# A change to a kernel

A Trainium2 kernel in Tile for eight cores. Each change is traced through the code before it is run; then its result is given, and at the end why.

## The inputs

From the reference program:

~~~python
D_MODEL = 1024
BATCH = 1
SEQ = 256
DEPTH = 2
EPS = 1e-6
POOL_WINDOWS = (2, 4, 8, 16)
N_POOL_GROUPS = len(POOL_WINDOWS)
POOL_GROUP_DIM = D_MODEL // N_POOL_GROUPS
HEAD_DIM = 64
HEADS_PER_GROUP = D_MODEL // HEAD_DIM
DILATED_PATTERNS = ((128, 1), (512, 4), (2048, 16))
N_ATT_GROUPS = len(DILATED_PATTERNS)
N_HEADS_TOTAL = N_ATT_GROUPS * HEADS_PER_GROUP
Q_WIDTH = N_HEADS_TOTAL * HEAD_DIM
KV_WIDTH = 2 * Q_WIDTH
MERGED_WIDTH = HEADS_PER_GROUP * HEAD_DIM
QBLK = 128
NEG_INF = -1e30
N_BUCKETS = 32
MAX_EXACT = N_BUCKETS // 2
MAX_DISTANCE = 2048
D_FF_DENSE = ((8 * D_MODEL // 3 + 255) // 256) * 256
N_EXPERTS = 8
TOP_K = 2
D_FF_EXPERT = 7 * D_MODEL // 2
MOE_BLOCK = 256
N_A_LAYERS = DEPTH // 2
N_B_LAYERS = DEPTH - N_A_LAYERS
N_DENSE = (DEPTH + 1) // 2
N_MOE = DEPTH // 2
kernel_name = "yoco_pool_dilated_moe_hybrid"
_drawn_inputs = setup_float32
def setup_float32(seed: int = 0) -> dict:
    key = jax.random.key(0)
    ks = jax.random.split(key, 20)
    def nrm(k, shape, fan_in):
        return jax.random.normal(k, shape, jnp.float32) * (fan_in ** -0.5)
    def gain(k, shape):
        return 1.0 + 0.05 * jax.random.normal(k, shape, jnp.float32)
    return {
        "x": jax.random.normal(ks[0], (BATCH, SEQ, D_MODEL), jnp.float32),
        "a_norm": gain(ks[1], (N_A_LAYERS, D_MODEL)),
        "a_proj": nrm(ks[2], (N_A_LAYERS, N_POOL_GROUPS, POOL_GROUP_DIM, POOL_GROUP_DIM), POOL_GROUP_DIM),
        "a_scale": gain(ks[3], (N_A_LAYERS, D_MODEL)),
        "kv_norm": gain(ks[4], (D_MODEL,)),
        "w_kv": nrm(ks[5], (D_MODEL, KV_WIDTH), D_MODEL),
        "b_norm": gain(ks[6], (N_B_LAYERS, D_MODEL)),
        "w_q": nrm(ks[7], (N_B_LAYERS, D_MODEL, Q_WIDTH), D_MODEL),
        "w_o": nrm(ks[8], (N_B_LAYERS, MERGED_WIDTH, D_MODEL), MERGED_WIDTH),
        "rel_bias": 0.5 * jax.random.normal(ks[9], (N_BUCKETS, N_HEADS_TOTAL), jnp.float32),
        "ffn_norm": gain(ks[10], (DEPTH, D_MODEL)),
        "dense_w_gate": nrm(ks[11], (N_DENSE, D_MODEL, D_FF_DENSE), D_MODEL),
        "dense_w_up": nrm(ks[12], (N_DENSE, D_MODEL, D_FF_DENSE), D_MODEL),
        "dense_w_down": nrm(ks[13], (N_DENSE, D_FF_DENSE, D_MODEL), D_FF_DENSE),
        "moe_router": nrm(ks[14], (N_MOE, D_MODEL, N_EXPERTS), D_MODEL),
        "moe_w_gate": nrm(ks[15], (N_MOE, N_EXPERTS, D_MODEL, D_FF_EXPERT), D_MODEL),
        "moe_w_up": nrm(ks[16], (N_MOE, N_EXPERTS, D_MODEL, D_FF_EXPERT), D_MODEL),
        "moe_w_down": nrm(ks[17], (N_MOE, N_EXPERTS, D_FF_EXPERT, D_MODEL), D_FF_EXPERT),
        "final_norm": gain(ks[18], (D_MODEL,)),
    }
def setup_float32(seed=0):
    import zlib
    import numpy as np
    out = dict(_drawn_inputs(seed))
    spreads = {}
    factors = {'b_norm': 3.869}
    for name, (base, spread) in spreads.items():
        noise = np.random.default_rng([zlib.crc32(name.encode()), seed]).standard_normal(out[name].shape)
        drawn = base * np.exp(spread * noise) if base else spread * noise
        out[name] = __import__('jax').numpy.asarray(drawn.astype(out[name].dtype))
    for name, factor in factors.items():
        out[name] = (out[name] * factor).astype(out[name].dtype)
    return out
def setup_inputs():
    return {k: jnp.asarray(v).astype(jnp.bfloat16) for k, v in setup_float32(0).items()}
~~~

## The kernel

This version passes the check below. Parts that the changes do not touch are left out, as marked.

~~~python
import math
import numpy as np
import concourse.bass as bass
import concourse.tile as tile
from concourse import mybir
F32 = mybir.dt.float32
BF16 = mybir.dt.bfloat16
F16 = mybir.dt.float16
ACT = mybir.ActivationFunctionType
ALU = mybir.AluOpType
AX = mybir.AxisListType
NCORES = 8
D = 1024
S = 256
EPS = 1e-6
WINDOWS = (2, 4, 8, 16)
NEG = -1e30
FD = 352
FTS = ((0, 128), (128, 128), (256, 96))
FE = 3584
NF = 28
GROUPS = [list(range(8))]
ALL8 = ("core_a", "core_b", "hbm")
def input_shard_spec():
    return {
        "w_o": (None, ALL8, None),
        "dense_w_gate": (None, None, ALL8),
        "dense_w_up": (None, None, ALL8),
        "dense_w_down": (None, ALL8, None),
        "moe_w_gate": (None, ALL8, None, None),
        "moe_w_up": (None, ALL8, None, None),
        "moe_w_down": (None, ALL8, None, None),
    }
def _bf16(a):
    import ml_dtypes
    return np.ascontiguousarray(a).astype(ml_dtypes.bfloat16)
def _bucket(n):
    nf = np.maximum(n, 1).astype(np.float32)
    large = 16 + (np.log(nf / np.float32(16)) / np.float32(math.log(2048 / 16)) * np.float32(16)).astype(np.int32)
    large = np.minimum(large, 31)
    return np.where(n < 16, n, large)
C_ID, C_J, C_UT, C_SEL = 0, 128, 256, 384
NCST = 448
BAND_W = 272
def _constants():
    p = np.arange(128)
    cst = np.zeros((128, NCST), np.float32)
# ... lines 48 to 72 left out
def kernel(tc, ins, outs):
    nc = tc.nc
    V, A, PE, G, SP = nc.vector, nc.scalar, nc.tensor, nc.gpsimd, nc.sync
    out = outs[0]
    pid = nc.partition_id()
# ... lines 78 to 81 left out
    tev_d = nc.dram_tensor("tev_scratch", [2, 3, 384], BF16)
    CAP = 84
    EXTRA = (256 - CAP) // 2
    SYNC = mybir.DependencyInfo(mybir.DependencyClass.Sync, mybir.DependencyReason.DATA)
    import contextlib
    with contextlib.ExitStack() as es:
        wpool = es.enter_context(tc.sbuf_pool(name="wpool", bufs=1))
        pers = es.enter_context(tc.sbuf_pool(name="pers", bufs=1))
        psum = es.enter_context(tc.psum_pool(name="ps", bufs=6))
        psr = es.enter_context(tc.psum_pool(name="psr", bufs=1))
        def bank(dt=F32):
            if dt is F32:
                return psum.tile([128, 512], F32, tag="b", name="b")
            return psum.tile([128, 1024], F16, tag="b", name="bh")
        mg = [wpool.tile([128, 8, 512], BF16, name=f"mg{i}") for i in range(7)]
        mu = [wpool.tile([128, 8, 512], BF16, name=f"mu{i}") for i in range(6)]
        early = wpool.tile([128, 4096], BF16, name="early", tag="mu6")
        cst = pers.tile([128, NCST], F16, name="cst")
        ident = cst[:, C_ID:C_ID + 128]
        gbc = pers.tile([32, 1024], BF16, name="gbc", tag="gbc")
        nhalf = pers.tile([128, 8], F32, name="nhalf")
        gains = pers.tile([128, 5, 8], F32, name="gains")
        resid = [psr.tile([32, 512], F32, name=f"resid{h}") for h in range(2)]
        rt32 = pers.tile([128, 8, 8], F32, name="rt32")
        V.memset(nhalf[:], -0.5)
        invw = pers.tile([128, 8], F32, name="invw")
        for g in range(4):
            V.memset(invw[:, 2 * g:2 * g + 2], 1.0 / WINDOWS[g])
        zz = pers.tile([128, 512], BF16, name="zz")
        V.memset(zz[:], 0.0)
        ones = pers.tile([128, 128], F16, name="ones")
        V.memset(ones[:], 1.0)
        iota = pers.tile([128, 256], F16, name="iota")
        heavy = []
        def weight_dma(out, in_, depth=4):
            ins_ = SP.dma_start(out=out, in_=in_)
            if len(heavy) >= depth:
                tc.add_manual_dep(ins_.ins, heavy[-depth].ins.name, SYNC, reason="bounded backlog")
            heavy.append(ins_)
        def rstd(ss, n, name, pool):
            ms = pool.tile([ss.shape[0], n], F32, name=name + "_ms")
            V.scalar_tensor_tensor(ms[:], ss[:, :, 0], EPS, ss[:, :, 1], ALU.add, ALU.add)
            r = pool.tile([ss.shape[0], n], F32, name=name + "_r")
            G.tensor_tensor(r[:], ms[:], nhalf[0:ss.shape[0], 0:n], ALU.pow)
            return r
        def exchange_partials(part, recv):
            with tc.collective(replica_groups=GROUPS, shared_outs=[recv[:]], sems=1) as cc:
                inc = cc.remote_dma_broadcast_einops(
                    recv[:], part[:], remote_sem=cc.sems[0], rearrange="R (S p) t f -> S (R p) t f")
                cc.wait_inc(cc.sems[0], inc, acquire=[recv[:]])
        def gather_rows(src, dst):
            with tc.collective(replica_groups=GROUPS, shared_outs=[dst[:]], sems=1) as cc:
                inc = cc.remote_dma_broadcast_einops(
                    dst[:], src[:], remote_sem=cc.sems[0], repeat="R (t p) f -> S (R p) t f",
                    sizes={"t": 2, "p": 16})
                cc.wait_inc(cc.sems[0], inc, acquire=[dst[:]])
        def add_received(recv):
            for hf in range(2):
                for t in range(2):
                    mm = PE.matmul(resid[hf][:], lhsT=cst[:, C_SEL + 32 * t:C_SEL + 32 * t + 32],
                                   rhs=recv[:, t, hf * 512:(hf + 1) * 512], start=False, stop=(t == 1),
                                   skip_group_check=True)
            return mm
        def square_sums(ss, pool):
            sq = pool.tile([32, 2, 512], BF16, name="rsq", tag="y")
            for hf in range(2):
                A.activation(sq[:, hf, :], resid[hf][:], ACT.Square, scale=1.0 / 32, accum_out=ss[:, 0, hf:hf + 1])
        def keep_warm(n, after=None):
            with (tc.issue_after(after.ins) if after is not None else contextlib.nullcontext()):
                wb = bank()
                for _ in range(n):
                    PE.matmul(wb[:], lhsT=zz[:, 0:128], rhs=zz[:], start=True, stop=True)
        def buf_e(name):
            return pers.tile([128, 2, 1024], F16, name=name, tag="E4")
        def buf_f(name, dt=F16):
            return pers.tile([128, 2, 1024], dt, name=name, tag="F4")
        with tc.sbuf_pool(name="front", bufs=1) as fr:
            wq = fr.tile([128, 8, 3, 128], BF16, name="wq")
            wk = fr.tile([128, 8, 3, 128], BF16, name="wk")
            wv = fr.tile([128, 8, 3, 128], BF16, name="wv")
            sa_cm = tc.sbuf_pool(name="sa", bufs=1)
            sa = sa_cm.__enter__()
            warm = sa.tile([128, 1], F32, name="warm")
            A.activation(warm[:], nhalf[:, 0:1], ACT.Square)
            x = sa.tile([128, 2, 1024], BF16, name="x")
            for t in range(2):
                SP.dma_start(out=x[:, t, :], in_=ins["x"][0, t * 128:(t + 1) * 128, :])
            grow = sa.tile([40, 128], BF16, name="grow")
# ... lines 170 to 172 left out
            band = sa.tile([128, 4, BAND_W], F16, name="band")
            SP.dma_start(out=cst[:], in_=cst_d[:, :])
            SP.dma_start(out=band[:], in_=band_d[:, :, :])
            proj = sa.tile([128, 8, 256], BF16, name="proj", tag="C4")
            SP.dma_start(out=proj[:], in_=ins["a_proj"][0].rearrange("g (c p) d -> p (g c) d", p=128))
            sbc = early[:, 2304:3328]
            srow = sa.tile([1, 1024], BF16, name="srow")
# ... lines 180 to 182 left out
            relx = sa.tile([33, 3, 2], BF16, name="relx")
            V.memset(relx[32:33, :, :], NEG)
            dg = sa.tile([128, 8, FD], BF16, name="dg")
            du = sa.tile([128, 8, FD], BF16, name="du")
# ... lines 187 to 189 left out
            dd = sa.tile([128, 3, 1024], BF16, name="dd")
            SP.dma_start(out=dd[:, 0:2, :], in_=ins["dense_w_down"][0, 0:256, :].rearrange("(k p) f -> p k f", p=128))
            SP.dma_start(out=dd[0:96, 2, :], in_=ins["dense_w_down"][0, 256:352, :])
            xm = fr.tile([32, 1024], BF16, name="xm")
# ... lines 194 to 197 left out
            rtb = fr.tile([128, 8, 8], BF16, name="rtb")
# ... lines 199 to 208 left out
            wo = fr.tile([128, 1024], BF16, name="wo")
            weight_dma(wo[:], ins["w_o"][0])
            SP.dma_start(out=gbc[:], in_=ins["ffn_norm"][1:2, :].partition_broadcast(32))
            def load_gate_up(i, qs=range(4)):
                for q in qs:
                    for wt, nm in ((mg, "moe_w_gate"), (mu, "moe_w_up")):
                        weight_dma(wt[i][:, 2 * q:2 * q + 2, :],
                                   ins[nm][0, 0, q * 256:(q + 1) * 256, i * 512:(i + 1) * 512].rearrange("(k p) f -> p k f", p=128))
            keep_warm(11)
            ssx = sa.tile([128, 2, 2], F32, name="ssx")
            V.memset(ssx[:], 0.0)
            sqx = sa.tile([128, 2, 1024], F16, name="sqx", tag="A4")
            xn = fr.tile([128, 2, 1024], F16, name="xn", tag="D4")
# ... lines 222 to 236 left out
            gw = sa.tile([128, 8], F32, name="gw")
# ... lines 238 to 243 left out
            projs = fr.tile([128, 8, 256], F16, name="projs")
            gq = fr.tile([128, 8], F32, name="gq")
# ... lines 246 to 250 left out
            pooledT = fr.tile([128, 8, 256], F16, name="pooledT")
# ... lines 252 to 263 left out
            hg = sa.tile([128, 8, 256], F16, name="hg", tag="C4")
            sqh = sa.tile([128, 8, 256], BF16, name="sqh", tag="A4")
# ... lines 266 to 279 left out
            hdn = sa.tile([128, 3, 256], F16, name="hdn")
            rh = sa.tile([128, 256], F32, name="rh")
            gu = {}
            def gate_up(i, parts=(0, 1)):
                f0, fw = FTS[i]
                gu.setdefault(i, {})
                for j in parts:
                    w = (dg, du)[j]
                    ps_ = gu[i][j] = bank()
                    for k in range(8):
                        PE.matmul(ps_[0:fw, 0:256], lhsT=w[:, k, f0:f0 + fw], rhs=hg[:, k, :],
                                  start=(k == 0), stop=(k == 7))
            def act_mul(i):
                f0, fw = FTS[i]
                gp_, up_ = gu[i][0], gu[i][1]
                gs = sa.tile([128, 256], F32, name=f"gs{i}", tag="gs", bufs=2)
                V.tensor_tensor(gs[0:fw, :], gp_[0:fw, 0:256], rh[0:fw, :], ALU.mult)
                A.activation(gs[0:fw, :], gs[0:fw, :], ACT.Silu)
                V.tensor_tensor(hdn[0:fw, i, :], up_[0:fw, 0:256], gs[0:fw, :], ALU.mult)
            warm1 = sa.tile([128, 1], F32, name="warm1")
# ... lines 300 to 305 left out
            mh = sa.tile([128, 2], F32, name="mh")
            V.tensor_scalar(mh[:], ssp[:, 0:2], 1.0 / D, EPS, ALU.mult, ALU.add)
            rcol = sa.tile([128, 2], F32, name="rcol")
            G.tensor_tensor(rcol[:], mh[:], nhalf[:, 0:2], ALU.pow)
            diag = sa.tile([128, 2, 128], F16, name="diag")
# ... lines 311 to 323 left out
            part = fr.tile([128, 2, 1024], F16, name="part", tag="D4")
# ... lines 325 to 337 left out
            inc = cc1.remote_dma_broadcast_einops(recv[:], part[:], remote_sem=cc1.sems[0], rearrange="R (S p) t f -> S (R p) t f")
            cc1.wait_inc(cc1.sems[0], inc, acquire=[recv[:]])
            pm = fr.tile([128, 8, 2, 16], F16, name="pm")
            pview = pooledT[:].rearrange("p c (t s) -> p c t s", t=2)
# ... lines 342 to 364 left out
            bfl = fr.tile([128, 2, 3, 256], BF16, name="bfl")
# ... lines 366 to 368 left out
            mu.append(wpool.tile([128, 8, 512], BF16, name="mu6", tag="mu6"))
# ... lines 370 to 375 left out
            sa_cm.__exit__(None, None, None)
            sc_cm = tc.sbuf_pool(name="sc", bufs=1, reuse_waits="tile")
            sc = sc_cm.__enter__()
            added = add_received(recv)
            h2 = sc.tile([32, 1024], F16, name="h2")
            A.copy(h2[:, 0:512], resid[0][:])
            h2c = V.tensor_copy(h2[:, 512:1024], resid[1][:])
            inc = cc1.remote_dma_broadcast_einops(hx[:], h2[:], remote_sem=cc1.sems[1], repeat="R (t p) f -> S (R p) t f",
                                                  sizes={"t": 2, "p": 16})
            cc1.wait_inc(cc1.sems[1], inc, acquire=[hx[:]])
            cc1_cm.__exit__(None, None, None)
            with tc.issue_after(h2c.ins):
# ... lines 388 to 391 left out
            hnT = sc.tile([128, 8, 256], F16, name="hnT")
# ... lines 393 to 401 left out
            ss2 = sc.tile([128, 2, 2], F32, name="ss2")
            V.memset(ss2[:], 0.0)
            sq2 = sc.tile([128, 2, 1024], BF16, name="sq2")
# ... lines 405 to 407 left out
            diag2 = sc.tile([128, 2, 128], F16, name="diag2")
            for t in range(2):
                V.tensor_scalar(diag2[:, t, :], ident, r2[:, t:t + 1], None, ALU.mult)
            qT = sc.tile([128, 3, 256], F16, name="qT")
            kT = sc.tile([128, 3, 256], F16, name="kT")
            vt = sc.tile([128, 2, 384], F16, name="vt")
            rh2 = sc.tile([128, 256], F32, name="rh2")
            def bias_mm(dst, t, hh, g0, g1):
                w = (t + 1) * 128
                PE.matmul(dst[:, 0:(g1 - g0) * w], lhsT=cst[:, C_J:C_J + 128], rhs=bfl[:, hh, g0:g1, 256 - w:256],
                          start=True, stop=False, skip_group_check=True)
            def qk_mm(dst, o, t, hh, g):
                hs = slice(64 * hh, 64 * hh + 64)
                w = (t + 1) * 128
                PE.matmul(dst[:, o:o + w], lhsT=qT[hs, g, t * 128:(t + 1) * 128], rhs=kT[hs, g, 0:w], start=False, stop=True,
                          skip_group_check=True)
# ... lines 424 to 468 left out
            def softmax_front(t, hh):
                tiles = [lgA[hh][:, 0:512], lgB[hh][:, 0:256]] if t == 1 else [lg0[hh][:, 0:384]]
                nm2 = sc.tile([128, 2], F32, name=f"nm{t}{hh}")
# ... lines 472 to 474 left out
                if t == 1:
                    nm1 = sc.tile([128, 1], F32, name=f"nmx{t}{hh}")
                    last = V.tensor_tensor(nm1[:], nm2[:, 0:1], nm2[:, 1:2], ALU.min)
                    nmx = nm1[:]
                P = sc.tile([128, 768], F16, name=f"P{t}{hh}")
                psm = sc.tile([128, 2], F32, name=f"psm{t}{hh}")
# ... lines 481 to 487 left out
            def vchain(t, hh, prev):
                o = 768 if t == 1 else 384
                P, psm = Ps[t, hh], sums[t, hh]
                with (tc.issue_after(prev.ins) if prev is not None else contextlib.nullcontext()):
                    tot = psm[:, 0:1]
                    if t == 1:
                        pst = sc.tile([128, 1], F32, name=f"pst{t}{hh}")
                        V.tensor_tensor(pst[:], psm[:, 0:1], psm[:, 1:2], ALU.add)
                        tot = pst[:]
                    pri = sc.tile([128, 1], F32, name=f"pri{t}{hh}")
                    V.reciprocal(pri[:], tot)
                    return V.tensor_scalar(P[:, 0:o], P[:, 0:o], pri[:], None, ALU.mult)
            prev = softmax_front(1, 0)
            with tc.issue_after(prev.ins):
                prev = softmax_front(1, 1)
            with tc.issue_after(prev.ins):
                prev = V.tensor_scalar(vt[:, 0, :], vps[0][:, 0:384], r2[:, 0:1], None, ALU.mult)
            prev = vchain(1, 0, prev)
            with tc.issue_after(prev.ins):
                prev = softmax_front(0, 0)
            prev = vchain(1, 1, prev)
            with tc.issue_after(prev.ins):
                prev = V.tensor_scalar(vt[:, 1, :], vps[1][:, 0:384], r2[:, 1:2], None, ALU.mult)
            with tc.issue_after(prev.ins):
                prev = softmax_front(0, 1)
            prev = vchain(0, 0, prev)
            prev = vchain(0, 1, prev)
            oT = sc.tile([128, 256], F16, name="oT")
            ob = {}
            for t, hh in units:
                hs = slice(64 * hh, 64 * hh + 64)
                nk = t + 1
                P = Ps[t, hh]
                ptp = bank(F16)
                for b in range(3 * nk):
                    PE.transpose(ptp[:, b * 128:(b + 1) * 128], P[:, b * 128:(b + 1) * 128], ident)
                PT = sc.tile([128, 768], F16, name=f"PT{t}{hh}", tag="PT", bufs=2)
                (V.tensor_copy if hh == 0 else A.copy)(PT[:, 0:384 * nk], ptp[:, 0:384 * nk])
                if hh == 0:
                    ob[t] = bank()
                op = ob[t]
                for b in range(3 * nk):
                    g, kt = b // nk, b % nk
                    PE.matmul(op[hs, 0:128], lhsT=vt[:, kt, g * 128 + 64 * hh:g * 128 + 64 * hh + 64],
                              rhs=PT[:, b * 128:(b + 1) * 128], start=(b == 0), stop=(b == 3 * nk - 1))
                if hh == 1:
                    A.copy(oT[:, t * 128:(t + 1) * 128], op[:, 0:128])
            part2 = fr.tile([128, 2, 1024], F16, name="part2", tag="D4")
            recv2 = buf_e("recv2")
            for t in (1, 0):
                for hf in range(2):
                    dp = bank()
                    PE.matmul(dp[:], lhsT=oT[:, t * 128:(t + 1) * 128], rhs=wo[:, hf * 512:(hf + 1) * 512], start=True, stop=True)
                    (V.tensor_copy if hf == 0 else A.copy)(part2[:, t, hf * 512:(hf + 1) * 512], dp[:])
            hx3 = buf_f("hx3")
            ge = pers.tile([128, 2, 2], F32, name="ge")
            cc2_cm = tc.collective(replica_groups=GROUPS, shared_outs=[recv2[:], hx3[:], ge[:]], sems=3)
            cc2 = cc2_cm.__enter__()
            inc = cc2.remote_dma_broadcast_einops(recv2[:], part2[:], remote_sem=cc2.sems[0], rearrange="R (S p) t f -> S (R p) t f")
            cc2.wait_inc(cc2.sems[0], inc, acquire=[recv2[:]])
            keep_warm(9)
            add_received(recv2)
            sc_cm.__exit__(None, None, None)
        with tc.sbuf_pool(name="back", bufs=1, reuse_waits="tile") as bk:
            md = [[bk.tile([128, 4, 512], BF16, name=f"md{h}{i}") for i in range(7)] for h in range(2)]
# ... lines 553 to 558 left out
            h3 = bk.tile([32, 1024], F32, name="h3", tag="t4")
            h3g = bk.tile([32, 1024], F16, name="h3g", tag="h3g")
            identf = bk.tile([32, 32], F32, name="identf")
            V.tensor_copy(identf[:], cst[0:32, C_ID:C_ID + 32])
            ss3 = bk.tile([32, 1, 2], F32, name="ss3")
            sq3 = bk.tile([32, 2, 512], BF16, name="sq3", tag="y")
            def sq_act(hf):
                A.activation(sq3[:, hf, :], resid[hf][:], ACT.Square, scale=1.0 / 32, accum_out=ss3[:, 0, hf:hf + 1])
            sq_act(0)
            V.tensor_copy(h3[:, 512:1024], resid[1][:])
            A.copy(h3[:, 0:512], resid[0][:])
            V.tensor_tensor(h3g[:, 0:512], h3[:, 0:512], gbc[:, 0:512], ALU.mult)
            sq_act(1)
            r3 = rstd(ss3, 1, "r3", bk)
            with tc.issue_after(nc.cur_bb.bb.instructions[-2]):
                h3gl = V.tensor_tensor(h3g[:, 512:1024], h3[:, 512:1024], gbc[:, 512:1024], ALU.mult)
            h3p = bank()
            for k in (4, 5, 6, 7, 0, 1, 2, 3):
                PE.transpose(h3p[:, k * 32:(k + 1) * 32], h3[:, k * 128:(k + 1) * 128], identf[:])
            h3T = bk.tile([128, 8, 32], F32, name="h3T", tag="xsT")
            A.copy(h3T[:].rearrange("p a b -> p (a b)"), h3p[:, 0:256])
            lp = bank()
            for k in range(8):
                PE.matmul(lp[0:32, 0:8], lhsT=h3T[:, k, :], rhs=rt32[:, k, :], start=(k == 0), stop=(k == 7))
            gate = bk.tile([32, 8, 2], F32, name="gate")
            top = bk.tile([32, 8], F32, name="top")
            V.max(top[:], lp[0:32, 0:8])
            nv1 = bk.tile([32, 1], F32, name="nv1")
            V.tensor_scalar(nv1[:], top[:, 0:1], r3[:], -1.0, ALU.mult, ALU.mult)
            ee = bk.tile([32, 8], F32, name="ee")
            A.activation(ee[:], lp[0:32, 0:8], ACT.Exp, bias=nv1[:], scale=r3[:])
            V.tensor_scalar(gate[:, :, 1], top[:], 0.0, r3[:], ALU.mult, ALU.add)
            gm = bk.tile([32, 8], F32, name="gm")
            gsum = bk.tile([32, 1], F32, name="gsum")
            V.scalar_tensor_tensor(gm[:], lp[0:32, 0:8], top[:, 1:2], ee[:], ALU.is_ge, ALU.mult, accum_out=gsum[:])
            gri = bk.tile([32, 1], F32, name="gri")
            V.reciprocal(gri[:], gsum[:])
            V.tensor_scalar(gate[:, :, 0], gm[:], gri[:], None, ALU.mult)
            warm2 = bk.tile([32, 1], F32, name="warm2")
            A.activation(warm2[:], ee[:, 0:1], ACT.Silu)
            inc1 = cc2.remote_dma_broadcast_einops(ge[:], gate[:], remote_sem=cc2.sems[2],
                                                   rearrange="R (t p) S c -> S (R p) t c", sizes={"t": 2, "p": 16})
            inc0 = cc2.remote_dma_broadcast_einops(
                hx3[:], h3g[:], remote_sem=cc2.sems[1], repeat="R (t p) f -> S (R p) t f", sizes={"t": 2, "p": 16})
            cc2.wait_inc(cc2.sems[2], inc1, acquire=[ge[:]])
            cc2.wait_inc(cc2.sems[1], inc0, acquire=[hx3[:]])
            cc2_cm.__exit__(None, None, None)
            keep_warm(12)
            mk = bk.tile([128, 2], F16, name="mk")
            V.tensor_scalar(mk[:], ge[:, :, 0], 0.0, None, ALU.is_gt)
            cp = bank()
            PE.matmul(cp[:, 0:2], lhsT=cst[:, C_UT:C_UT + 128], rhs=mk[:], start=True, stop=False, skip_group_check=True)
            PE.matmul(cp[:, 1:2], lhsT=ones[:], rhs=mk[:, 0:1], start=False, stop=True, skip_group_check=True)
            key = bk.tile([128, 2], F32, name="key")
            V.tensor_tensor(key[:], cp[:, 0:2], mk[:], ALU.mult)
            cnt = bank()
            for t in range(2):
                PE.matmul(cnt[0:1, 0:1], lhsT=ones[:, 0:1], rhs=mk[:, t:t + 1], start=(t == 0), stop=(t == 1))
            over = bk.tile([1, 1], F32, name="over")
            V.tensor_scalar(over[:], cnt[0:1, 0:1], float(CAP + EXTRA), None, ALU.is_gt)
            cnt_i = bk.tile([1, 1], mybir.dt.int32, name="cnt_i")
            V.scalar_tensor_tensor(cnt_i[:], cnt[0:1, 0:1], float(CAP), over[:], ALU.is_gt, ALU.add)
            keep_warm(4)
            fbc = pers.tile([32, 1024], BF16, name="fbc", tag="gbc")
            weight_dma(fbc[:], ins["final_norm"][None, :].partition_broadcast(32))
            part3 = bk.tile([128, 2, 1024], F16, name="part3")
            MX = max(CAP, EXTRA)
            Pm = bk.tile([128, 2, MX], F16, name="Pm")
            Pg = bk.tile([128, 2, MX], F16, name="Pg")
            xsT = bk.tile([128, 8, MX], F16, name="xsT", tag="xsT")
            gT = bk.tile([MX, 256], F16, name="gT")
            hm = bk.tile([128, NF, MX], F16, name="hm")
            y = bk.tile([MX, 1024], F16, name="y", tag="y")
            yTs = [bk.tile([128, 4, CAP], F16, name="yT0", tag="t4"), bk.tile([128, 4, CAP], F16, name="yT1")]
            regs = []
            ENGS = (mybir.EngineType.PE, mybir.EngineType.DVE, mybir.EngineType.Activation)
            def gate_up_pass(lo, n):
                slots = iota[:, lo:lo + n]
                for t in range(2):
                    V.tensor_scalar(Pm[:, t, 0:n], slots, key[:, t:t + 1], ge[:, t, 1:2], ALU.is_equal, ALU.mult)
                for q in range(2):
                    xp = bank()
                    for di in range(4):
                        d = 4 * q + di
                        for t in range(2):
                            PE.matmul(xp[:, di * n:(di + 1) * n], lhsT=hx3[:, t, d * 128:(d + 1) * 128], rhs=Pm[:, t, 0:n],
                                      start=(t == 0), stop=(t == 1))
                    (V.tensor_copy if q == 0 else A.copy)(xsT[:, 4 * q:4 * q + 4, 0:n], xp[:, 0:4 * n].rearrange("p (a b) -> p a b", a=4))
                for t in range(2):
                    V.tensor_scalar(Pg[:, t, 0:n], slots, key[:, t:t + 1], ge[:, t, 0:1], ALU.is_equal, ALU.mult)
                for b in range(7):
                    gg, uu = bank(), bank()
                    for ps_, wt in ((gg, mg), (uu, mu)):
                        for fi in range(4):
                            o = fi * n
                            for k in range(8):
                                PE.matmul(ps_[:, o:o + n], lhsT=wt[b][:, k, fi * 128:fi * 128 + 128], rhs=xsT[:, k, 0:n],
                                          start=(k == 0), stop=(k == 7))
                    sg = bk.tile([128, 4 * MX], F16, tag="sg", name=f"sg{lo}{b}", bufs=2)
                    A.activation(sg[:, 0:4 * n], gg[:, 0:4 * n], ACT.Silu)
                    V.tensor_tensor(hm[:, b * 4:(b + 1) * 4, 0:n], sg[:, 0:4 * n].rearrange("p (a b) -> p a b", a=4),
                                    uu[:, 0:4 * n].rearrange("p (a b) -> p a b", a=4), ALU.mult)
                    if b == 1 and lo == 0:
                        regs.append(nc.values_load(cnt_i[0:1, 0:1], engines=tuple(ENGS), min_val=0, max_val=2))
                    if b == 0:
                        gp = bank(F16)
                        for t in range(2):
                            PE.transpose(gp[0:n, t * 128:(t + 1) * 128], Pg[:, t, 0:n], ident)
                        V.tensor_copy(gT[0:n, :], gp[0:n, 0:256])
            def extra_pass(lo, n):
                gate_up_pass(lo, n)
                for hf in range(2):
                    h0 = hf * 512
                    yp = bank()
                    for f in range(NF):
                        PE.matmul(yp[0:n, :], lhsT=hm[:, f, 0:n], rhs=md[hf][f // 4][:, f % 4, :], start=(f == 0), stop=(f == NF - 1))
                    A.copy(y[0:n, h0:h0 + 512], yp[0:n, :])
                    for t in range(2):
                        dp = bank()
                        PE.matmul(dp[:], lhsT=gT[0:n, t * 128:(t + 1) * 128], rhs=y[0:n, h0:h0 + 512], start=True, stop=True)
                        V.tensor_tensor(part3[:, t, h0:h0 + 512], part3[:, t, h0:h0 + 512], dp[:], ALU.add)
            gate_up_pass(0, CAP)
            n = CAP
            FW = 18
            def ws(yp, hf, f0, f1):
                for f in range(f0, f1):
                    for d in range(4):
                        mm = PE.matmul(yp[:, d * n:(d + 1) * n], lhsT=md[hf][f // 4][:, f % 4, d * 128:(d + 1) * 128],
                                       rhs=hm[:, f, 0:n], start=False, stop=(f == f1 - 1), skip_group_check=True)
                return mm
            def zeroed():
                yp = bank()
                PE.matmul(yp[:, 0:4 * n], lhsT=zz[:, 0:128], rhs=zz[:, 0:4 * n], start=True, stop=False, skip_group_check=True)
                return yp
            def scatter(hf):
                h0 = hf * 512
                for t in range(2):
                    dp = bank()
                    PE.matmul(dp[:], lhsT=gT[0:n, t * 128:(t + 1) * 128], rhs=y[0:n, h0:h0 + 512], start=True, stop=True)
                    (V.tensor_copy if t == 0 else A.copy)(part3[:, t, h0:h0 + 512], dp[:])
            yp0 = zeroed()
            ws(yp0, 0, 0, NF)
            tc.switch_hint({e: regs[0] for e in ENGS}, 3, "extra")
            V.tensor_copy(yTs[0][:].rearrange("p a b -> p (a b)"), yp0[:, 0:4 * n])
            ypt = zeroed()
            mm = ws(ypt, 1, 0, 8)
            with tc.issue_after(mm.ins):
                yt = bank(F16)
                for d in range(4):
                    PE.transpose(yt[0:n, d * 128:(d + 1) * 128], yTs[0][:, d, :], ident)
            A.copy(y[0:n, 0:512], yt[0:n, 0:512])
            mm = ws(ypt, 1, 8, FW)
            V.tensor_copy(yTs[1][:].rearrange("p a b -> p (a b)"), ypt[:, 0:4 * n])
            with tc.issue_after(mm.ins):
                scatter(0)
            yp1 = bank()
            for f in range(FW, NF):
                PE.matmul(yp1[0:n, :], lhsT=hm[:, f, 0:n], rhs=md[1][f // 4][:, f % 4, :], start=(f == FW), stop=False, skip_group_check=True)
                if f == NF - 4:
                    for d in range(4):
                        PE.matmul(yp1[0:n, d * 128:(d + 1) * 128], lhsT=yTs[1][:, d, :], rhs=ident, start=False, stop=False, skip_group_check=True)
            A.copy(y[0:n, 512:1024], yp1[0:n, :])
            scatter(1)
            for arm in tc.Switch({e: regs[0] for e in ENGS}, 3, "extra"):
                for j in range(arm):
                    extra_pass(CAP + j * EXTRA, EXTRA)
            recv3 = buf_e("recv3")
            exchange_partials(part3, recv3)
            add_received(recv3)
            ss4 = bk.tile([32, 1, 2], F32, name="ss4")
            square_sums(ss4, bk)
            r4 = rstd(ss4, 1, "r4", bk)
            fo32 = bk.tile([32, 512], F32, name="fo32", tag="t4")
            fo = bk.tile([32, 1024], BF16, name="fo", tag="h3g")
            V.tensor_tensor(fo32[:], resid[1][:], fbc[:, 512:1024], ALU.mult)
            V.scalar_tensor_tensor(fo[:, 0:512], resid[0][:], r4[:], fbc[:, 0:512], ALU.mult, ALU.mult)
            A.activation(fo[:, 512:1024], fo32[:], ACT.Copy, scale=r4[:])
            fin = buf_f("fin", BF16)
            with tc.collective(replica_groups=GROUPS, shared_outs=[fin[:]], sems=2) as cc:
                incs = [cc.remote_dma_broadcast_einops(fin[:, t, :], fo[16 * t:16 * t + 16, :], remote_sem=cc.sems[t],
                                                       repeat="R p f -> S (R p) f") for t in range(2)]
                for t in range(2):
                    cc.wait_inc(cc.sems[t], incs[t], acquire=[fin[:, t, :]])
            for t in range(2):
                SP.dma_start(out=out[0, t * 128:(t + 1) * 128, :], in_=fin[:, t, :])
~~~

## The check

Each version is built for the chip and then run in the instruction-level simulator with its race detector on. The run must end, and the outputs must be finite and agree with the reference within bounds. A version can fail by a data race, a semaphore race, a deadlock, NaN or inf, wrong values, a read of memory that it has not written, or a refusal by the build. The simulator fills memory that was never written with NaN and refuses most reads of bytes that still belong to an earlier tile. Tile gives a tile its slot at its first write; tiles of one tag take their slots in the order in which the code first writes them, while other ready work may be reordered; a deadlock over slots is found when the kernel is built. The race detector takes semaphore waits and drains, with what follows from them, as order. Queue order serves between TensorE's matmuls and transposes, except in the row-tile case below; on another engine it does not order a compute instruction's write after an earlier compute instruction's read, whatever the distance. It also counts as data races, when nothing orders them, two engines on one PSUM bank and 32-partition quadrant, reads included; two matmuls from different row tiles of one tiling mode into one bank and quadrant; and two Pool instructions in which different Q7 cores both read or both write the same 16 partitions, the cores being counted from each operand's start partition. A wait on an engine's compute instruction covers its earlier compute instructions. Most reads of SBUF or PSUM bytes last written under another tensor's name are refused, padding included.

## Change 1, to the kernel above

~~~diff
--- before.py
+++ after.py
@@ -540,7 +540,7 @@
                     PE.matmul(dp[:], lhsT=oT[:, t * 128:(t + 1) * 128], rhs=wo[:, hf * 512:(hf + 1) * 512], start=True, stop=True)
                     (V.tensor_copy if hf == 0 else A.copy)(part2[:, t, hf * 512:(hf + 1) * 512], dp[:])
             hx3 = buf_f("hx3")
-            ge = pers.tile([128, 2, 2], F32, name="ge")
+            ge = pers.tile([128, 2, 9], F32, name="ge")
             cc2_cm = tc.collective(replica_groups=GROUPS, shared_outs=[recv2[:], hx3[:], ge[:]], sems=3)
             cc2 = cc2_cm.__enter__()
             inc = cc2.remote_dma_broadcast_einops(recv2[:], part2[:], remote_sem=cc2.sems[0], rearrange="R (S p) t f -> S (R p) t f")
@@ -580,93 +580,84 @@
             lp = bank()
             for k in range(8):
                 PE.matmul(lp[0:32, 0:8], lhsT=h3T[:, k, :], rhs=rt32[:, k, :], start=(k == 0), stop=(k == 7))
-            gate = bk.tile([32, 8, 2], F32, name="gate")
+            gate = bk.tile([32, 9], F32, name="gate")
             top = bk.tile([32, 8], F32, name="top")
             V.max(top[:], lp[0:32, 0:8])
             nv1 = bk.tile([32, 1], F32, name="nv1")
             V.tensor_scalar(nv1[:], top[:, 0:1], r3[:], -1.0, ALU.mult, ALU.mult)
             ee = bk.tile([32, 8], F32, name="ee")
             A.activation(ee[:], lp[0:32, 0:8], ACT.Exp, bias=nv1[:], scale=r3[:])
-            V.tensor_scalar(gate[:, :, 1], top[:], 0.0, r3[:], ALU.mult, ALU.add)
+            V.tensor_copy(gate[:, 8:9], r3[:])
             gm = bk.tile([32, 8], F32, name="gm")
             gsum = bk.tile([32, 1], F32, name="gsum")
             V.scalar_tensor_tensor(gm[:], lp[0:32, 0:8], top[:, 1:2], ee[:], ALU.is_ge, ALU.mult, accum_out=gsum[:])
             gri = bk.tile([32, 1], F32, name="gri")
             V.reciprocal(gri[:], gsum[:])
-            V.tensor_scalar(gate[:, :, 0], gm[:], gri[:], None, ALU.mult)
+            V.tensor_scalar(gate[:, 0:8], gm[:], gri[:], None, ALU.mult)
             warm2 = bk.tile([32, 1], F32, name="warm2")
             A.activation(warm2[:], ee[:, 0:1], ACT.Silu)
             inc1 = cc2.remote_dma_broadcast_einops(ge[:], gate[:], remote_sem=cc2.sems[2],
-                                                   rearrange="R (t p) S c -> S (R p) t c", sizes={"t": 2, "p": 16})
+                                                   repeat="R (t p) c -> S (R p) t c", sizes={"t": 2, "p": 16})
             inc0 = cc2.remote_dma_broadcast_einops(
                 hx3[:], h3g[:], remote_sem=cc2.sems[1], repeat="R (t p) f -> S (R p) t f", sizes={"t": 2, "p": 16})
             cc2.wait_inc(cc2.sems[2], inc1, acquire=[ge[:]])
             cc2.wait_inc(cc2.sems[1], inc0, acquire=[hx3[:]])
             cc2_cm.__exit__(None, None, None)
-            keep_warm(12)
+            keep_warm(9)
             mk = bk.tile([128, 2], F16, name="mk")
-            V.tensor_scalar(mk[:], ge[:, :, 0], 0.0, None, ALU.is_gt)
+            go = bk.tile([128, 2], F32, name="go")
+            V.tensor_scalar(mk[:].unsqueeze(2), ge[:, :, bass.ds(pid, 1)], 0.0, None, ALU.is_gt)
             cp = bank()
             PE.matmul(cp[:, 0:2], lhsT=cst[:, C_UT:C_UT + 128], rhs=mk[:], start=True, stop=False, skip_group_check=True)
             PE.matmul(cp[:, 1:2], lhsT=ones[:], rhs=mk[:, 0:1], start=False, stop=True, skip_group_check=True)
             key = bk.tile([128, 2], F32, name="key")
             V.tensor_tensor(key[:], cp[:, 0:2], mk[:], ALU.mult)
-            cnt = bank()
-            for t in range(2):
-                PE.matmul(cnt[0:1, 0:1], lhsT=ones[:, 0:1], rhs=mk[:, t:t + 1], start=(t == 0), stop=(t == 1))
-            over = bk.tile([1, 1], F32, name="over")
-            V.tensor_scalar(over[:], cnt[0:1, 0:1], float(CAP + EXTRA), None, ALU.is_gt)
-            cnt_i = bk.tile([1, 1], mybir.dt.int32, name="cnt_i")
-            V.scalar_tensor_tensor(cnt_i[:], cnt[0:1, 0:1], float(CAP), over[:], ALU.is_gt, ALU.add)
             keep_warm(4)
             fbc = pers.tile([32, 1024], BF16, name="fbc", tag="gbc")
             weight_dma(fbc[:], ins["final_norm"][None, :].partition_broadcast(32))
-            part3 = bk.tile([128, 2, 1024], F16, name="part3")
+            part3 = [bk.tile([128, 2, 512], F16, name=f"part3{h}") for h in range(2)]
             MX = max(CAP, EXTRA)
-            Pm = bk.tile([128, 2, MX], F16, name="Pm")
-            Pg = bk.tile([128, 2, MX], F16, name="Pg")
-            xsT = bk.tile([128, 8, MX], F16, name="xsT", tag="xsT")
             gT = bk.tile([MX, 256], F16, name="gT")
             hm = bk.tile([128, NF, MX], F16, name="hm")
             y = bk.tile([MX, 1024], F16, name="y", tag="y")
             yTs = [bk.tile([128, 4, CAP], F16, name="yT0", tag="t4"), bk.tile([128, 4, CAP], F16, name="yT1")]
-            regs = []
-            ENGS = (mybir.EngineType.PE, mybir.EngineType.DVE, mybir.EngineType.Activation)
-            def gate_up_pass(lo, n):
-                slots = iota[:, lo:lo + n]
+            def select(P, lo, n, col):
                 for t in range(2):
-                    V.tensor_scalar(Pm[:, t, 0:n], slots, key[:, t:t + 1], ge[:, t, 1:2], ALU.is_equal, ALU.mult)
+                    V.tensor_scalar(P[:, t, :], iota[:, lo:lo + n], key[:, t:t + 1], (ge[:, t, 8:9] if col else go[:, t:t + 1]), ALU.is_equal, ALU.mult)
+            def gather_slots(Pm, xsT, n):
                 for q in range(2):
                     xp = bank()
                     for di in range(4):
                         d = 4 * q + di
                         for t in range(2):
-                            PE.matmul(xp[:, di * n:(di + 1) * n], lhsT=hx3[:, t, d * 128:(d + 1) * 128], rhs=Pm[:, t, 0:n],
+                            PE.matmul(xp[:, di * n:(di + 1) * n], lhsT=hx3[:, t, d * 128:(d + 1) * 128], rhs=Pm[:, t, :],
                                       start=(t == 0), stop=(t == 1))
-                    (V.tensor_copy if q == 0 else A.copy)(xsT[:, 4 * q:4 * q + 4, 0:n], xp[:, 0:4 * n].rearrange("p (a b) -> p a b", a=4))
-                for t in range(2):
-                    V.tensor_scalar(Pg[:, t, 0:n], slots, key[:, t:t + 1], ge[:, t, 0:1], ALU.is_equal, ALU.mult)
+                    (V.tensor_copy if q == 0 else A.copy)(xsT[:, 4 * q:4 * q + 4, :], xp[:, 0:4 * n].rearrange("p (a b) -> p a b", a=4))
+            def gate_up(xsT, Pg, n, tag):
                 for b in range(7):
                     gg, uu = bank(), bank()
                     for ps_, wt in ((gg, mg), (uu, mu)):
                         for fi in range(4):
                             o = fi * n
                             for k in range(8):
-                                PE.matmul(ps_[:, o:o + n], lhsT=wt[b][:, k, fi * 128:fi * 128 + 128], rhs=xsT[:, k, 0:n],
+                                PE.matmul(ps_[:, o:o + n], lhsT=wt[b][:, k, fi * 128:fi * 128 + 128], rhs=xsT[:, k, :],
                                           start=(k == 0), stop=(k == 7))
-                    sg = bk.tile([128, 4 * MX], F16, tag="sg", name=f"sg{lo}{b}", bufs=2)
+                    sg = bk.tile([128, 4 * MX], F16, tag="sg", name=f"sg{tag}{b}", bufs=2)
                     A.activation(sg[:, 0:4 * n], gg[:, 0:4 * n], ACT.Silu)
                     V.tensor_tensor(hm[:, b * 4:(b + 1) * 4, 0:n], sg[:, 0:4 * n].rearrange("p (a b) -> p a b", a=4),
                                     uu[:, 0:4 * n].rearrange("p (a b) -> p a b", a=4), ALU.mult)
-                    if b == 1 and lo == 0:
-                        regs.append(nc.values_load(cnt_i[0:1, 0:1], engines=tuple(ENGS), min_val=0, max_val=2))
                     if b == 0:
                         gp = bank(F16)
                         for t in range(2):
-                            PE.transpose(gp[0:n, t * 128:(t + 1) * 128], Pg[:, t, 0:n], ident)
+                            PE.transpose(gp[0:n, t * 128:(t + 1) * 128], Pg[:, t, :], ident)
                         V.tensor_copy(gT[0:n, :], gp[0:n, 0:256])
-            def extra_pass(lo, n):
-                gate_up_pass(lo, n)
+            def extra_pass(lo, n, first):
+                ex = pers.tile([128, 12, n], F16, name=f"ex{lo}", tag="E4")
+                xsT, Pm, Pg = ex[:, 0:8, :], ex[:, 8:10, :], ex[:, 10:12, :]
+                select(Pm, lo, n, 1)
+                select(Pg, lo, n, 0)
+                gather_slots(Pm, xsT, n)
+                gate_up(xsT, Pg, n, lo)
                 for hf in range(2):
                     h0 = hf * 512
                     yp = bank()
@@ -676,8 +667,27 @@
                     for t in range(2):
                         dp = bank()
                         PE.matmul(dp[:], lhsT=gT[0:n, t * 128:(t + 1) * 128], rhs=y[0:n, h0:h0 + 512], start=True, stop=True)
-                        V.tensor_tensor(part3[:, t, h0:h0 + 512], part3[:, t, h0:h0 + 512], dp[:], ALU.add)
-            gate_up_pass(0, CAP)
+                        if first:
+                            V.tensor_copy(part3[hf][:, t, :], dp[:])
+                        else:
+                            V.tensor_tensor(part3[hf][:, t, :], part3[hf][:, t, :], dp[:], ALU.add)
+            Pm = bk.tile([128, 2, CAP], F16, name="Pm")
+            Pg = bk.tile([128, 2, CAP], F16, name="Pg")
+            xsT = bk.tile([128, 8, CAP], F16, name="xsT", tag="xsT")
+            select(Pm, 0, CAP, 1)
+            gather_slots(Pm, xsT, CAP)
+            V.tensor_copy(go[:].unsqueeze(2), ge[:, :, bass.ds(pid, 1)])
+            select(Pg, 0, CAP, 0)
+            gate_up(xsT, Pg, CAP, "m")
+            mka = bk.tile([128, 2, 8], F16, name="mka")
+            V.tensor_scalar(mka[:], ge[:, :, 0:8], 0.0, None, ALU.is_gt)
+            cnt = bank()
+            for t in range(2):
+                PE.matmul(cnt[0:1, 0:8], lhsT=ones[:, 0:1], rhs=mka[:, t, :], start=(t == 0), stop=(t == 1))
+            cmax = bk.tile([1, 1], F32, name="cmax")
+            V.tensor_reduce(cmax[:], cnt[0:1, 0:8], AX.X, ALU.max)
+            cnt_i = bk.tile([1, 1], mybir.dt.int32, name="cnt_i")
+            V.tensor_copy(cnt_i[:], cmax[:])
             n = CAP
             FW = 18
             def ws(yp, hf, f0, f1):
@@ -691,14 +701,13 @@
                 PE.matmul(yp[:, 0:4 * n], lhsT=zz[:, 0:128], rhs=zz[:, 0:4 * n], start=True, stop=False, skip_group_check=True)
                 return yp
             def scatter(hf):
-                h0 = hf * 512
                 for t in range(2):
                     dp = bank()
-                    PE.matmul(dp[:], lhsT=gT[0:n, t * 128:(t + 1) * 128], rhs=y[0:n, h0:h0 + 512], start=True, stop=True)
-                    (V.tensor_copy if t == 0 else A.copy)(part3[:, t, h0:h0 + 512], dp[:])
+                    mm = PE.matmul(dp[:], lhsT=gT[0:n, t * 128:(t + 1) * 128], rhs=y[0:n, hf * 512:(hf + 1) * 512], start=True, stop=True)
+                    (V.tensor_copy if t == 0 else A.copy)(part3[hf][:, t, :], dp[:])
+                return mm
             yp0 = zeroed()
             ws(yp0, 0, 0, NF)
-            tc.switch_hint({e: regs[0] for e in ENGS}, 3, "extra")
             V.tensor_copy(yTs[0][:].rearrange("p a b -> p (a b)"), yp0[:, 0:4 * n])
             ypt = zeroed()
             mm = ws(ypt, 1, 0, 8)
@@ -709,8 +718,23 @@
             A.copy(y[0:n, 0:512], yt[0:n, 0:512])
             mm = ws(ypt, 1, 8, FW)
             V.tensor_copy(yTs[1][:].rearrange("p a b -> p (a b)"), ypt[:, 0:4 * n])
+            recv3_t = pers.tile([128, 2, 2, 512], F16, name="recv3", tag="E4")
+            recv3 = [recv3_t[:, h, :, :] for h in range(2)]
+            fin = hm[:].rearrange("p a b -> p (a b)")[:, 0:2048].bitcast(BF16).rearrange("p (t f) -> p t f", t=2)
+            cc_cm = tc.collective(replica_groups=GROUPS, shared_outs=[recv3_t[:]], sems=2)
+            cc = cc_cm.__enter__()
+            def send(hf):
+                inc = cc.remote_dma_broadcast_einops(recv3[hf], part3[hf][:], remote_sem=cc.sems[hf],
+                                                     rearrange="R (S p) t f -> S (R p) t f")
+                cc.wait_inc(cc.sems[hf], inc, acquire=[recv3[hf]])
+            def add3(hf):
+                for t in range(2):
+                    mm = PE.matmul(resid[hf][:], lhsT=cst[:, C_SEL + 32 * t:C_SEL + 32 * t + 32], rhs=recv3[hf][:, t, :],
+                                   start=False, stop=(t == 1), skip_group_check=True)
+                return mm
             with tc.issue_after(mm.ins):
                 scatter(0)
+            send(0)
             yp1 = bank()
             for f in range(FW, NF):
                 PE.matmul(yp1[0:n, :], lhsT=hm[:, f, 0:n], rhs=md[1][f // 4][:, f % 4, :], start=(f == FW), stop=False, skip_group_check=True)
@@ -718,26 +742,49 @@
                     for d in range(4):
                         PE.matmul(yp1[0:n, d * 128:(d + 1) * 128], lhsT=yTs[1][:, d, :], rhs=ident, start=False, stop=False, skip_group_check=True)
             A.copy(y[0:n, 512:1024], yp1[0:n, :])
-            scatter(1)
-            for arm in tc.Switch({e: regs[0] for e in ENGS}, 3, "extra"):
-                for j in range(arm):
-                    extra_pass(CAP + j * EXTRA, EXTRA)
-            recv3 = buf_e("recv3")
-            exchange_partials(part3, recv3)
-            add_received(recv3)
+            last = scatter(1)
             ss4 = bk.tile([32, 1, 2], F32, name="ss4")
-            square_sums(ss4, bk)
-            r4 = rstd(ss4, 1, "r4", bk)
-            fo32 = bk.tile([32, 512], F32, name="fo32", tag="t4")
+            sq4 = bk.tile([32, 2, 512], BF16, name="sq4", tag="sq4")
+            fo32 = bk.tile([32, 1024], F32, name="fo32", tag="t4")
             fo = bk.tile([32, 1024], BF16, name="fo", tag="h3g")
-            V.tensor_tensor(fo32[:], resid[1][:], fbc[:, 512:1024], ALU.mult)
-            V.scalar_tensor_tensor(fo[:, 0:512], resid[0][:], r4[:], fbc[:, 0:512], ALU.mult, ALU.mult)
-            A.activation(fo[:, 512:1024], fo32[:], ACT.Copy, scale=r4[:])
-            fin = buf_f("fin", BF16)
-            with tc.collective(replica_groups=GROUPS, shared_outs=[fin[:]], sems=2) as cc:
-                incs = [cc.remote_dma_broadcast_einops(fin[:, t, :], fo[16 * t:16 * t + 16, :], remote_sem=cc.sems[t],
-                                                       repeat="R p f -> S (R p) f") for t in range(2)]
-                for t in range(2):
-                    cc.wait_inc(cc.sems[t], incs[t], acquire=[fin[:, t, :]])
+            def norm_half(hf):
+                hs = slice(hf * 512, hf * 512 + 512)
+                A.activation(sq4[:, hf, :], resid[hf][:], ACT.Square, scale=1.0 / 32, accum_out=ss4[:, 0, hf:hf + 1])
+                V.tensor_tensor(fo32[:, hs], resid[hf][:], fbc[:, hs], ALU.mult)
+            def norm_end(name):
+                r4 = rstd(ss4, 1, name, bk)
+                V.tensor_scalar(fo[:, 0:768], fo32[:, 0:768], r4[:], None, ALU.mult)
+                A.activation(fo[:, 768:1024], fo32[:, 768:1024], ACT.Copy, scale=r4[:])
+            def share():
+                with tc.collective(replica_groups=GROUPS, shared_outs=[fin], sems=2) as c:
+                    incs = [c.remote_dma_broadcast_einops(fin[:, t, :], fo[16 * t:16 * t + 16, :], remote_sem=c.sems[t],
+                                                          repeat="R p f -> S (R p) f") for t in range(2)]
+                    for t in range(2):
+                        c.wait_inc(c.sems[t], incs[t], acquire=[fin[:, t, :]])
+            for hf in range(2):
+                with tc.issue_after(last.ins):
+                    last = add3(hf)
+                if hf == 0:
+                    send(1)
+                    keep_warm(8, last)
+                norm_half(hf)
+            norm_end("r4")
+            cc_cm.__exit__(None, None, None)
+            share()
+            nreg = nc.values_load(cnt_i[0:1, 0:1], min_val=0, max_val=256)
+            with tc.If(nreg > CAP, preferred_fallthrough_block=False):
+                extra_pass(CAP, EXTRA, True)
+                with tc.If(nreg > CAP + EXTRA):
+                    extra_pass(CAP + EXTRA, EXTRA, False)
+                recv3_t = pers.tile([128, 2, 2, 512], F16, name="recv3x", tag="E4")
+                recv3 = [recv3_t[:, h, :, :] for h in range(2)]
+                with tc.collective(replica_groups=GROUPS, shared_outs=[recv3_t[:]], sems=2) as cc:
+                    for hf in range(2):
+                        send(hf)
+                    for hf in range(2):
+                        add3(hf)
+                        norm_half(hf)
+                norm_end("r4x")
+                share()
             for t in range(2):
                 SP.dma_start(out=out[0, t * 128:(t + 1) * 128, :], in_=fin[:, t, :])
~~~

### Trace

1. The diff, hunk by hunk.
 - `ge` becomes [128, 2, 9] F32 in `pers` (it was [128, 2, 2]).
 - `gate` becomes [32, 9]: eight gates plus `r3`. `inc1` changes from `rearrange` to `repeat`, still on `cc2.sems[2]`.
 - `mk` reads column `bass.ds(pid, 1)` of `ge`; `go` [128, 2] is new. The old `cnt`, `over` and `cnt_i` block, `regs`, `ENGS` and `switch_hint` go.
 - `part3` splits into two [128, 2, 512] tiles. `Pm`, `Pg` and `xsT` shrink to 84 columns. `gate_up_pass` becomes `select`, `gather_slots` and `gate_up`.
 - `extra_pass` takes `ex` in tag E4 and a `first` flag.
 - `mka`, a new `cnt` bank, `cmax` and `cnt_i` come after the main pass.
 - `recv3_t` is in E4 with two semaphores; `fin` becomes a view of `hm`; there are `send`, `add3`, `norm_half`, `norm_end`, `share`, and tile `sq4`.
 - The Switch is replaced by nested `tc.If` after the first `share()`.

2. Gate layout. Core R holds 32 rows, (t p) with 16 p. `repeat="R (t p) c -> S (R p) t c"` puts row t*16+p of core R at partition 16R+p, slot t, on every core. `hx3` uses the same mapping with f for c, so tokens and gates line up. Columns 0 to 7 come from `gate[:, 0:8]` and column 8 from `V.tensor_copy(gate[:, 8:9], r3[:])`, so all nine are written before the send. The old form sent core S column S; now each core picks column `pid`. Core 0 reads column 0, core 3 column 3, core 7 column 7. That matches if `pid` numbers cores as S does; lines 78 to 81 are left out, and `pid = nc.partition_id()` itself is printed.

3. Shapes of the dynamic read. `mk[:].unsqueeze(2)` is [128, 2, 1] and `ge[:, :, bass.ds(pid, 1)]` is [128, 2, 1]. The operand is in SBUF, on VectorE, four-byte and element aligned for any column. `go` is filled the same way before `select(Pg, 0, CAP, 0)`, its first reader. `select` with col 1 uses `ge[:, t, 8:9]`; both pointer scalars are F32, as the Trainium skill's page "VectorE: DVE Perf Modes" requires.

4. Count. `mka` [128, 2, 8] feeds two matmuls into `cnt[0:1, 0:8]`, start at t = 0 and stop at t = 1. Each column is an expert's total, at most 256. `cmax` is the same on all cores because `ge` is replicated. So can cores take different branches and leave a collective waiting? Each evaluates `nreg > 84` on the same number, so all go in or all stay out. The positional order `AX.X, ALU.max` cannot be compared with a printed call; softmax_front is partly left out.

5. Split tail, main path. `scatter(0)` writes `part3[0]`, t = 0 by VectorE and t = 1 by ScalarE; `send(0)` sends it into `recv3[0]` on sems[0]. `scatter(1)` writes `part3[1]`, and `send(1)` uses sems[1]. No semaphore carries two streams. Could `add3(0)` block the PE before `scatter(1)` has issued, so that cores wait on each other? `last = scatter(1)` sets `last` to the second matmul of `scatter(1)`, and `with tc.issue_after(last.ins)` queues `add3(0)` behind it, so `add3(0)` comes after it. `add3(1)` follows `add3(0)`, and needs `send(1)`, whose data needs only `scatter(1)`. No cycle is formed.

6. Accumulation. `add3` uses start=False on `resid[hf]`, partitions 0 to 31, and adds to the values there. `norm_half(0)` has ScalarE and VectorE both read `resid[0]`: one bank, two engines. Tile orders same-bank pairs of two engines in a tensor, so they run one after the other. Meanwhile `add3(1)` is in `resid[1]`, another bank, and `keep_warm(8, last)` takes a `bank()` tile.

7. PSUM slots, six of tag b. Around the tail: `yp0` is freed by the `yTs[0]` copy; `ypt`, `yt`, two `dp`, `yp1`, then two more `dp` and the warm bank. Each has a reader or last matmul issued before six more first writes need it. `ypt` is drained by the `yTs[1]` copy, which does not wait for a later bank. No slot cycle.

8. Tag order. t4: `h3`, `yT0`, `fo32` (4096 bytes, the size of `h3`). `yT0` is last read by the four transposes; `fo32` comes after. h3g: `h3g`, then `fo`, after `inc0` has sent. E4: `recv2`, `recv3`, then `ex` and `recv3x` in the branch. `ex` is 12*86*2 = 2064 bytes against 4096. F4 keeps `hx3`, needed by the branch, since `fin` has left it.

9. `fin` on `hm`. `hm` has 28*86 = 2408 two-byte elements per partition; 0:2048 fits. Can a peer write `fin` while this core's `yp1` matmuls still read `hm`? `share()` names `shared_outs=[fin]`, an access of `hm` itself, and it is traced after those matmuls; its readiness thus has to follow the reads. Moreover `fo` on any core needs partials from all cores, each made after that core's `yp1` sum. That chain runs `yp1` matmuls, `A.copy(y…)`, `scatter(1)`, `send(1)`, every core's `add3(1)`, `norm_end`, then the remote write. The order therefore stands from the data alone. The name is the same tensor, and columns 84 and 85, unwritten by the main pass, are covered: 8*16 partitions times 1024 for each t.

10. Branch, if taken. `extra_pass(84, 86, True)` overwrites `hm`, after `fin` was acquired; slots 84 to 169. `first` copies into `part3`, without the main sum; `add3` then adds only the extra part to `resid`, which already has the main part. The nested If covers 170 to 255. `send` and `add3` read `recv3` and `cc` at call time, so the rebound names apply. `ss4` is written again by accum_out; `ss3` too is written that way without a memset, so it does not add to old contents.

11. Space, which grows by `sq4` and little else.
 - `mg`, `mu` and `md`: 57344 each, 172032 in all.
 - Printed `pers` tiles: 896+2048+32+160+256+32+1024+256+512+4096+4096+96 = 13504.
 - `bk`: t4 4096, h3g 2048, y 2048, xsT 1344, `part3` 4096, `Pm` and `Pg` 704, `gT` 512, `hm` 4832, `yT1` 672, sg 1408, `sq4` 2048, `identf` 128, `gate` 64, and about 21 small tiles at 32, 672; sum 24672.
 - Total 210208 of about 212992, leaving about 2.7 KiB. Left-out lines may add a little in `pers`; the printed lines fit.

12. Removed waits. The Switch's register load goes; `nc.values_load(cnt_i…)` now covers all engines, after `cnt_i`'s write, and is tracked as a read. The output DMAs read `fin` after the If, on either path written by a completed `share()`.

13. Weighing. No step gives a failure. The riskiest new access is the remote write of `fin` into `hm`; the chain through `send(1)` and `add3(1)` closes it. Remaining doubt lies in the space margin, collectives inside an If, and the dynamic column read. The forecast is that the run ends with correct outputs.

Verdict before the run: it passes the check (chance of passing: 73 in 100).

### Result

The version passed the check.

## Why change 1 passed

A near version deadlocked:

~~~text
concourse.bass_interp.DeadlockException: Deadlock detected!
Tile fin_1736 (needed by I-1737, InstRemoteDMABroadcastHostgenTriggerAnt from kernel.py::725) is waiting for a slot of tag 'F4' of pool 'pers' (bufs=1); all of that tag's slots are held by hx3_860.
If the tiles on a line above must be live at the same time, raise bufs= for their tag or give some of them another tag.
Core 0, ins I-1745, InstRemoteDMABroadcastHostgenTriggerAnt from kernel.py::727 deadlocked waiting for instruction I-1737, InstRemoteDMABroadcastHostgenTriggerAnt from kernel.py::725 to complete in instruction I-1745
[cut]
~~~

From that version to this one:

~~~diff
--- before.py
+++ after.py
@@ -721,6 +721,6 @@
             recv3_t = pers.tile([128, 2, 2, 512], F16, name="recv3", tag="E4")
             recv3 = [recv3_t[:, h, :, :] for h in range(2)]
-            fin = buf_f("fin", BF16)
-            cc_cm = tc.collective(replica_groups=GROUPS, shared_outs=[recv3_t[:], fin[:]], sems=4)
+            fin = hm[:].rearrange("p a b -> p (a b)")[:, 0:2048].bitcast(BF16).rearrange("p (t f) -> p t f", t=2)
+            cc_cm = tc.collective(replica_groups=GROUPS, shared_outs=[recv3_t[:]], sems=2)
             cc = cc_cm.__enter__()
             def send(hf):
@@ -756,9 +756,10 @@
                 V.tensor_scalar(fo[:, 0:768], fo32[:, 0:768], r4[:], None, ALU.mult)
                 A.activation(fo[:, 768:1024], fo32[:, 768:1024], ACT.Copy, scale=r4[:])
-            def share(sems):
-                incs = [cc.remote_dma_broadcast_einops(fin[:, t, :], fo[16 * t:16 * t + 16, :], remote_sem=sems[t],
-                                                       repeat="R p f -> S (R p) f") for t in range(2)]
-                for t in range(2):
-                    cc.wait_inc(sems[t], incs[t], acquire=[fin[:, t, :]])
+            def share():
+                with tc.collective(replica_groups=GROUPS, shared_outs=[fin], sems=2) as c:
+                    incs = [c.remote_dma_broadcast_einops(fin[:, t, :], fo[16 * t:16 * t + 16, :], remote_sem=c.sems[t],
+                                                          repeat="R p f -> S (R p) f") for t in range(2)]
+                    for t in range(2):
+                        c.wait_inc(c.sems[t], incs[t], acquire=[fin[:, t, :]])
             for hf in range(2):
                 with tc.issue_after(last.ins):
@@ -769,6 +770,6 @@
                 norm_half(hf)
             norm_end("r4")
-            share(cc.sems[2:4])
             cc_cm.__exit__(None, None, None)
+            share()
             nreg = nc.values_load(cnt_i[0:1, 0:1], min_val=0, max_val=256)
             with tc.If(nreg > CAP, preferred_fallthrough_block=False):
@@ -778,5 +779,5 @@
                 recv3_t = pers.tile([128, 2, 2, 512], F16, name="recv3x", tag="E4")
                 recv3 = [recv3_t[:, h, :, :] for h in range(2)]
-                with tc.collective(replica_groups=GROUPS, shared_outs=[recv3_t[:], fin[:]], sems=4) as cc:
+                with tc.collective(replica_groups=GROUPS, shared_outs=[recv3_t[:]], sems=2) as cc:
                     for hf in range(2):
                         send(hf)
@@ -784,6 +785,6 @@
                         add3(hf)
                         norm_half(hf)
-                    norm_end("r4x")
-                    share(cc.sems[2:4])
+                norm_end("r4x")
+                share()
             for t in range(2):
                 SP.dma_start(out=out[0, t * 128:(t + 1) * 128, :], in_=fin[:, t, :])
~~~

The easiest place to break was the home of the final rows. `extra_pass` reads `hx3` through `gather_slots` inside the If, after the main `share()`, so `hx3` must keep the single F4 slot until then. The near version took `fin` from `buf_f("fin", BF16)`, also tag F4. Its message says `fin_1736` waits for a slot of F4 with `hx3_860` holding it. The waiting instruction, line 725, is the collective's entry, `cc = cc_cm.__enter__()`, whose `shared_outs` name `fin`; the first line of `send`, 727, waits for it. `fin` needs `hx3` released, and `hx3`'s last reader is in the branch behind both: a cycle.

The passing version has `fin = hm[:].rearrange(...)`, which asks for no slot. The view fits: 28*86 = 2408 two-byte elements against 2048. The kernel before the change could use `buf_f` because its Switch, with the last `hx3` reads, stood before `fin`.

Reusing `hm` is safe by data: a core sends `fo` only after `norm_end`, which needs both halves of the partials from all eight cores, and each core's half-1 partial is made after its last `hm` reads. In the arm the same chain runs through `send` and `add3` again. The rule, one F4 slot held until its last reader, comes from the message and `bufs=1`.

The semaphore regrouping (four in `cc` to two plus a separate collective) also differs; the message blames only the slot.

On a chip. No chip run of this version is shown, and a pass in the simulator leaves that open.

The trace in hindsight. Steps 8 and 9 decided it: "F4 keeps `hx3`, needed by the branch, since `fin` has left it", then the data chain for `hm`.

Step 9 is false in "each made after that core's `yp1` sum": the half-0 partials come from `scatter(0)` and do not depend on `yp1`; only the half-1 partials do, and the chain that the step then gives runs through those. Step 3 overstates where it says that the Trainium skill's page requires F32: the page asks only that two pointer scalars share a dtype, which they do.

Step 2 rested on `pid` numbering cores as S does. The pass settles the build's space, the dynamic column and collectives inside an If being accepted; whether the arm ran is not shown.

To carry over. When a tile's last read moves into a later branch, check that nothing issued before that branch, and needed by it, first writes a tile of the same single-slot tag.
